# Attention, gated feed-forward and bidirectional gated recurrence trunk in split fp32

A Trainium2 kernel in Tile, and a series of changes to it. Each change is traced through the code, then its result is given.

The kernel runs an attention layer, a feed-forward layer, a gated linear recurrence in both directions and a second feed-forward layer over 256 tokens of 2048 features. Weights other than the gates' stream through the five-slot `raw`, `hi` and `lo` tags; each is split into a rounded float32r part and a remainder, and a product is the sum of three partial products, which `three` and `product` form in PSUM by three matmuls and `blocks` by two, with `evac` adding the two halves. The feed-forward `unit` replaces eight block products by seven on the chunks in `SEVEN`. PE instructions keep the order of the code while the other engines may be reordered within their dependencies; `later` and `step` place small pieces of PE work between the weight matmuls by counting steps. PSUM has two pools of four banks, `acc` for projections and `pm` for everything else, four of the seven products included, and `x_tm` holds the residual stream by token.

## The inputs

The reference program's inputs, by name, type and shape:

~~~text
x: float32 [1, 256, 2048]
norm_mix: float32 [2, 2048]
norm_ffn: float32 [2, 2048]
attn_w_qkv: float32 [1, 2048, 3072]
attn_q_gain: float32 [1, 128]
attn_k_gain: float32 [1, 128]
attn_w_o: float32 [1, 2048, 2048]
rnn_w_in: float32 [1, 2048, 4096]
rnn_conv_w: float32 [1, 4, 2048]
rnn_conv_b: float32 [1, 2048]
rnn_w_a: float32 [1, 2, 8, 256, 256]
rnn_b_a: float32 [1, 2, 2048]
rnn_w_i: float32 [1, 2, 8, 256, 256]
rnn_b_i: float32 [1, 2, 2048]
rnn_lambda: float32 [1, 2, 2048]
rnn_w_out: float32 [1, 2048, 2048]
ffn_w_gate: float32 [2, 2048, 5632]
ffn_w_up: float32 [2, 2048, 5632]
ffn_w_down: float32 [2, 5632, 2048]
~~~

## The kernel

This version passes the check below.

~~~python
from contextlib import ExitStack
from functools import partial
import numpy as np
import concourse.bacc as bacc
import concourse.bass as bass
import concourse.tile as tile
from concourse import mybir
from concourse._compat import with_exitstack
from concourse.bass_utils import run_bass_kernel_spmd
F32 = mybir.dt.float32
F32R = mybir.dt.float32r
AF = mybir.ActivationFunctionType
ALU = mybir.AluOpType
AX = mybir.AxisListType
P = 128
S = 256
D = 2048
KT = D // P
NQ = 16
NKV = 4
GROUP = NQ // NKV
NBLK = 8
DFF = 5632
PARTS = [16, 16, 12]
UNIT = 4
SEVEN = (0, 4)
HALF = 8
CHUNK = HALF * P
WIDE = 512
NW = D // WIDE
COMMON = {"nsq", "ssq", "nm", "nr", "rsq_s"}
EPS = 1e-6
LRU_C = 8.0
GRID_W = 64
WARM = 11
FIRST = 26
ONES = 22
NORM = 9
SPREAD = 22
ROTATE = (6, 10, 14, 18)
KEYS = (52, 55, 58, 61)
VALUE = 30
USUAL = (17, 22, 17, 8, 9)
LATE = ((10, 23, 15, 13, 9), (5, 15, 17, 9, 5))
GATE_BUFS = 4
WHEN = (18, 25, 32, 39, 42, 46, 50, 54, 58, 60, 62, 64, 66, 70, 74)
WHEN_LAST = (5, 9, 13, 17, 19, 20, 21, 24, 24, 25, 26, 27, 33, 39, 39)
PK = {}
_o = 0
for _n, _w in (
    ("norm_mix", 32), ("gains", 2), ("norm_ffn", 32), ("conv_w", 64), ("conv_b", 16),
    ("b_a", 32), ("b_i", 32), ("lam", 32),
):
    PK[_n] = _o
    _o += _w
PKW = _o
PK0 = 34
AXES = [64 * a + 32 * h + f for h in range(2) for a in range(2) for f in range(32)]
@with_exitstack
def trunk(ctx, tc, w, out):
    nc = tc.nc
    act, dve, pool, pe, sync = nc.scalar, nc.vector, nc.gpsimd, nc.tensor, nc.sync
    cst = ctx.enter_context(tc.tile_pool(name="cst", bufs=1))
    wp = ctx.enter_context(tc.tile_pool(name="wp", bufs=3))
    xp = ctx.enter_context(tc.tile_pool(name="xp", bufs=16))
    tp = ctx.enter_context(tc.tile_pool(name="tp", bufs=2))
    scope = [tp]
    ps_a = ctx.enter_context(tc.tile_pool(name="ps_a", bufs=4, space=bass.MemoryType.PSUM))
    ps_m = ctx.enter_context(tc.tile_pool(name="ps_m", bufs=4, space=bass.MemoryType.PSUM))
    uid = [0]
    def nm(s):
        uid[0] += 1
        return f"{s}_{uid[0]}"
    def tmp(tag, shape=(P, S), dt=F32, bufs=2):
        pl = tp if tag in COMMON else scope[-1]
        return pl.tile(list(shape), dt, tag=tag, name=nm(tag), bufs=bufs)
    newest = {}
    def follow(i, j):
        tc.add_manual_dep(
            i.ins, j.ins.name,
            mybir.DependencyInfo(mybir.DependencyClass.NoSync, mybir.DependencyReason.DATA),
            reason="order",
        )
    def load_half(src, pieces=1, then=None):
        raw = wp.tile([P, CHUNK], F32, tag="raw", name=nm("raw"), bufs=5)
        hi = wp.tile([P, CHUNK], F32R, tag="hi", name=nm("hi"), bufs=5)
        lo = wp.tile([P, CHUNK], F32R, tag="lo", name=nm("lo"), bufs=5)
        newest["load"] = sync.dma_start(out=raw.rearrange("p (a b) -> p a b", a=src.shape[1]), in_=src)
        for i in range(pieces):
            sl = slice(i * CHUNK // pieces, (i + 1) * CHUNK // pieces)
            if i == pieces - 1 and then:
                then()
            newest["cast"] = act.copy(hi[:, sl], raw[:, sl])
            dve.tensor_tensor(lo[:, sl], raw[:, sl], hi[:, sl].bitcast(F32), ALU.subtract)
        return hi, lo
    def load_seven(srcs):
        raw, hi, lo = ([wp.tile([P, 2, WIDE], dt, tag=t, name=nm(t), bufs=5) for _ in range(2)]
                       for t, dt in (("raw", F32), ("hi", F32R), ("lo", F32R)))
        for r, src in zip(raw, srcs):
            sync.dma_start(out=r, in_=src)
        sums, hs, ls = (tmp(t, (P, 4, WIDE), dt, bufs=1) for t, dt in (("ws", F32), ("wsh", F32R), ("wsl", F32R)))
        (b11, b21), (b12, b22) = ([r[:, j, :] for j in range(2)] for r in raw)
        t1, t3, t2, t4 = (sums[:, i, :] for i in range(4))
        act.copy(hi[0], raw[0])
        dve.tensor_tensor(lo[0], raw[0], hi[0][:].bitcast(F32), ALU.subtract)
        for o, x, y in ((t1, b11, b12), (t3, b12, b22), (t2, t1, b22), (t4, t2, b21)):
            dve.tensor_tensor(o, x, y, ALU.add)
        act.copy(hi[1][:, 1, :], b22)
        dve.tensor_tensor(lo[1][:, 1, :], b22, hi[1][:, 1, :].bitcast(F32), ALU.subtract)
        for i in range(2):
            sl = slice(2 * i, 2 * i + 2)
            act.copy(hs[:, sl, :], sums[:, sl, :])
            dve.tensor_tensor(ls[:, sl, :], sums[:, sl, :], hs[:, sl, :].bitcast(F32), ALU.subtract)
        got = {f"t{n}": (hs[:, i, :], ls[:, i, :]) for i, n in enumerate((1, 3, 2, 4))}
        for n, i, j in (("b11", 0, 0), ("b21", 0, 1), ("b22", 1, 1)):
            got[n] = hi[i][:, j, :], lo[i][:, j, :]
        return got
    def halves(src):
        return [src[:, a : a + HALF, :] for a in range(0, KT, HALF)]
    def pairs(src):
        return [src[c] for c in range(src.shape[0])]
    def out_order(src, late=1):
        groups = [pairs(src[g]) for g in range(NW)]
        return sum([g[:-late] for g in groups[:2]] + [g[-late:] for g in groups[:2]] + groups[2:], [])
    def ffn_order(l):
        at = np.cumsum([0] + PARTS) // UNIT
        units = []
        for i in range(at[-1]):
            both = [(w[f"w_gate{l}"][i, c], w[f"w_up{l}"][i, c]) for c in range(KT // 2)]
            units.append(sum(([b] if c in SEVEN else list(b) for c, b in enumerate(both)), []))
        seq = sum(units[: at[1]], [])
        for p in range(len(PARTS)):
            more = units[at[p + 1] : at[p + 2]] if p + 1 < len(PARTS) else []
            down = w[f"w_down{l}_{p}"]
            seq += sum(more[:1], []) + (sum(map(pairs, down), []) if more else out_order(down, UNIT // 2)) + sum(more[1:], [])
        return seq
    order = [w["w_k"][i] for i in range(2 * KT // 4)]
    order += sum((halves(w["w_qv"][h % 20]) for h in range(NQ, NQ + 20)), [])
    order += out_order(w["w_o"]) + ffn_order(0)
    for b in range(-1, NBLK):
        xin = range(2 * b + 2, 2 * b + 4) if b + 1 < NBLK else []
        yin = range(KT + 2 * b, KT + 2 * b + 2) if b >= 0 else []
        both = [halves(w["w_in"][c]) for c in (*xin, *yin)]
        order += sum(zip(*both), ()) if b < 0 else sum(both, [])
    order += out_order(w["w_out"]) + ffn_order(1)
    taken = [0]
    def half():
        n = taken[0]
        taken[0] += 1
        if n == 0:
            return load_half(order[n], 2, partial(load_x, 0, 4))
        if n < KT // 2 and n % 2 == 0:
            load_x(2 * n, 4)
        if n == KT // 2 - 2:
            load_tables()
        got = (load_seven if isinstance(order[n], tuple) else load_half)(order[n])
        if n == KT // 2 + 1:
            follow(sync.dma_start(out=x_tm, in_=w["xt"]), newest["load"])
        if n in (KT // 2 + 2, KT // 2 + 3):
            token_squares(n - KT // 2 - 2)
        return got
    def narrow():
        hi, lo = half()
        return [(hi[:, i * P : (i + 1) * P], lo[:, i * P : (i + 1) * P]) for i in range(HALF)]
    clock = [0]
    waiting = []
    def later(delay, fn):
        waiting.append((clock[0] + delay, fn))
    def step():
        clock[0] += 1
        due = [i for i, (t, _) in enumerate(waiting) if t <= clock[0]]
        if due:
            waiting.pop(due[0])[1]()
    def flush():
        while waiting:
            waiting.pop(0)[1]()
    def new_acc():
        return ps_a.tile([P, 2 * S], F32, tag="acc", name=nm("acc"))
    TURNED = ((0, 0), (0, 1), (1, 1), (1, 0))
    def blocks(acc, wt, xs, k0, total=KT):
        for i in range(0, len(wt), 2):
            last = k0 + i + 2 == total
            for n, (j, part) in enumerate(TURNED):
                k, w, stop = k0 + i + j, wt[i + j][part], last and n == 3
                if part:
                    pe.matmul(acc[:, S:], w, xs[k][:, :S], start=False, stop=stop)
                else:
                    pe.matmul(acc, w, xs[k], start=(k == 0), stop=stop)
                if n % 2:
                    step()
    def project(xs):
        acc = new_acc()
        for k0 in range(0, len(xs), HALF):
            blocks(acc, narrow(), xs, k0, len(xs))
        return acc
    def three(o, hi, lo, x, start, stop):
        pe.matmul(o, hi, x[:, :S], start=start, stop=False)
        pe.matmul(o, hi, x[:, S:], start=False, stop=False)
        pe.matmul(o, lo, x[:, :S], start=False, stop=stop)
    def project_sums(xs, n):
        banks = [new_acc() for _ in range(n)]
        for k0 in range(0, KT, HALF):
            wts = [narrow() for _ in banks]
            for i in range(0, HALF, HALF // n):
                for bank, wt in zip(banks, wts):
                    for k in range(k0 + i, k0 + i + HALF // n):
                        three(bank[:, :S], *wt[k - k0], xs[k], k == 0, k == KT - 1)
                        step()
        return [(bank[:, :S], bank[:, S:]) for bank in banks]
    def block(xs, k, a):
        return tuple(xs[k][:, s + a * P : s + (a + 1) * P] for s in (0, S))
    def product(o, x, wt, start, stop):
        (xh, xl), (wh, wl) = x, wt
        pe.matmul(o, xh, wh, start=start, stop=False)
        pe.matmul(o, xl, wh, start=False, stop=False)
        step()
        pe.matmul(o, xh, wl, start=False, stop=stop)
        step()
    def wide(accs, xs, k0, total, fresh=None):
        hi, lo = half()
        fresh = fresh or (k0 == 0, k0 == 0)
        for j in range(CHUNK // WIDE):
            k = k0 + j
            wh, wl = (t[:, j * WIDE : (j + 1) * WIDE] for t in (hi, lo))
            for a in range(2):
                product(accs[a], block(xs, k, a), (wh, wl), j == 0 and fresh[a], k == total - 1)
    def wide_project(xs, total):
        accs = [new_acc() for _ in range(2)]
        for k0 in range(0, total, 2):
            wide(accs, xs, k0, total)
        return accs
    def add_residual(g, accs, norm, store=False):
        for a in range(2):
            o = x_tm[:, a, g * WIDE : (g + 1) * WIDE]
            dve.tensor_tensor(o, o, accs[a], ALU.add)
            if store:
                sync.dma_start(out=out[:, a, g * WIDE : (g + 1) * WIDE], in_=o)
        if norm is not None:
            norm.add(g)
    def groups(xs, total, ready, between, done):
        front = [[new_acc() for _ in range(2)] for _ in range(2)]
        for accs in front:
            for k0 in range(0, ready, 2):
                wide(accs, xs, k0, total)
        between()
        for g in range(NW):
            for k0 in range(ready, total, 2) if g < 2 else ():
                wide(front[g], xs, k0, total)
            done(g, front[g] if g < 2 else wide_project(xs, total))
    def output(xs, norm, close):
        def between():
            flush()
            close()
        groups(xs, KT, KT - 2, between, partial(add_residual, norm=norm))
        norm.finish()
    def evac(acc, tag):
        t = tmp(tag, bufs=4)
        act.copy(t, acc[:, S:])
        dve.tensor_tensor(t, acc[:, :S], t, ALU.add)
        return t
    def split(dst, src):
        dve.tensor_copy(dst[:, :S], src)
        dve.tensor_tensor(dst[:, S:], src, dst[:, :S].bitcast(F32), ALU.subtract)
    x_tm = cst.tile([P, 2, D], F32, tag="x", name="x")
    ident = cst.tile([P, P], F32, tag="ident", name="ident")
    pk = cst.tile([P, PKW], F32, tag="pk", name="pk")
    at = ctx.enter_context(ExitStack())
    ap = at.enter_context(tc.tile_pool(name="ap", bufs=2))
    scope.append(ap)
    xq = [ap.tile([P, 4, S], F32, tag=f"xq{k}", name=f"xq{k}", bufs=1) for k in range(KT // 4)]
    cn = ap.tile([P, 2 * S], F32, tag="cn", name="cn", bufs=1)
    ones = cst.tile([P, P], F32, tag="ones", name="ones")
    act.dma_start(out=pk[:, :PK0], in_=w["pk"][:, :PK0])
    pool.memset(ones, 1.0)
    idle = ps_m.tile([P, P], F32, tag="pm", name=nm("pm"))
    for i in range(WARM):
        pe.matmul(idle, ones, ones, start=True, stop=True)
    rope_c, rope_s = cn[:, :S], cn[:, S:]
    def col(name, i):
        o = PK[name] + i
        return pk[:, o : o + 1]
    def turn_blocks(src, engines, own=None):
        turned = tmp("turned", (P, 2, WIDE), bufs=1)
        own = tmp("hid", (P, 2, WIDE), bufs=1) if own is None else own
        dve.transpose(turned, src)
        t = own.rearrange("p a (b c) -> p (a b) c", c=S)
        for i in range(4):
            of = turned[32 * i : 32 * i + 32].rearrange("p a (k j c) -> p k a j c", k=4, j=4)
            for j in range(4):
                to = t[32 * j : 32 * j + 32].rearrange("p k (a i c) -> p k a i c", a=2, i=4)
                eng = engines[(4 * i + j) % len(engines)]
                (eng.copy if eng is act else eng.tensor_copy)(to[:, :, :, i, :], of[:, :, :, j, :])
        return t
    class Norm:
        def __init__(self, gname, gofs):
            self.g = (gname, gofs)
            self.xs = []
            self.ss = tmp("ssq", (P, 2, NW))
            self.forms = {}
        def scale(self, src):
            k = len(self.xs)
            g = col(self.g[0], self.g[1] + k)
            t = xp.tile([P, 2 * S], F32R, tag="xg", name=nm("xg"), bufs=16)
            act.activation(t[:, :S], src, AF.Copy, scale=g)
            dve.scalar_tensor_tensor(t[:, S:], src, g, t[:, :S].bitcast(F32), ALU.mult, ALU.subtract)
            self.xs.append(t)
        def square(self, g, a):
            sq = tmp("nsq", (P, WIDE), bufs=1)
            o = x_tm[:, a, g * WIDE : (g + 1) * WIDE]
            return act.activation(sq, o, AF.Square, accum_out=self.ss[:, a, g : g + 1])
        def add(self, g):
            self.turn(g)
            for a in range(2):
                self.square(g, a)
        def turn(self, g):
            t = turn_blocks(x_tm[:, :, g * WIDE : (g + 1) * WIDE], (act, pool))
            for k in range(4):
                self.scale(t[:, k, :])
            for i in range(2):
                if self.g[0] == "norm_ffn" and 2 * g + i in SEVEN:
                    self.form(2 * g + i, t[:, 2 * i : 2 * i + 2, :])
        def form(self, c, src):
            v, t = tmp("fv", (P, 2, S), bufs=1), tmp("fw", (P, 4, P), bufs=1)
            for j in range(2):
                act.activation(v[:, j, :], src[:, j, :], AF.Copy, scale=col(self.g[0], self.g[1] + 2 * c + j))
            (a11, a21), (a12, a22) = ([v[:, j, a * P : (a + 1) * P] for a in range(2)] for j in range(2))
            for i, x, y, op in (
                (0, a21, a22, ALU.subtract), (1, a11, a21, ALU.subtract),
                (2, t[:, 0, :], a11, ALU.subtract), (3, a12, t[:, 2, :], ALU.add),
            ):
                pool.tensor_tensor(t[:, i, :], x, y, op)
            hi, lo = (tmp(f"f{n}", (P, 4, P), F32R, bufs=len(SEVEN)) for n in "hl")
            act.copy(hi, t)
            dve.tensor_tensor(lo, t, hi[:].bitcast(F32), ALU.subtract)
            self.forms[c] = [(hi[:, i, :], lo[:, i, :]) for i in range(4)]
        def mean(self):
            ms = tmp("nm", (P, 2))
            dve.tensor_reduce(ms, self.ss, AX.X, ALU.add)
            return ms
        def finish(self):
            ms = self.mean()
            dve.tensor_scalar(ms, ms, 1.0 / D, EPS, ALU.mult, ALU.add)
            self.r = rsqrt(ms, "nr")
        def spread(self):
            dg, pst = tmp("dg", bufs=1), ps_m.tile([P, 2 * S], F32, tag="pm", name=nm("pm"))
            for a in range(2):
                sl = slice(a * P, a * P + P)
                dve.tensor_scalar(dg[:, sl], ident, self.r[:, a : a + 1], None, ALU.mult)
                pe.matmul(pst[:, sl], ones, dg[:, sl], start=True, stop=True)
            self.row = tmp("row", bufs=1)
            act.copy(self.row, pst[:, :S])
    def rsqrt(v, tag):
        shape = v.shape
        r = tmp(tag, shape)
        t = tmp("rsq_t" if shape[1] == S else "rsq_s", shape)
        table_act(t, v, AF.Ln)
        table_act(r, t, AF.Exp, scale=-0.5)
        dve.tensor_tensor(t, v, r, ALU.mult)
        dve.scalar_tensor_tensor(t, t, -0.5, r, ALU.mult, ALU.mult)
        dve.scalar_tensor_tensor(r, t, 1.5, r, ALU.add, ALU.mult)
        return r
    prev = [None]
    def table_op(i):
        if prev[0] is not None:
            follow(i, prev[0])
        prev[0] = i
    def table_act(*a, **k):
        table_op(act.activation(*a, **k))
    def ln_exp_tables():
        table_op(act.preload_act_table_set("natural_log_exp_and_others"))
    ln_exp_tables()
    n0 = Norm("norm_mix", 0)
    def load_x(k0, n):
        a = k0 % 4
        sync.dma_start(out=xq[k0 // 4][:, a : a + n, :], in_=w["x"][:, k0 : k0 + n, :])
        for k in range(n):
            n0.scale(xq[k0 // 4][:, a + k, :])
    eb = ap.tile([P, S], F32, tag="eb", name="eb", bufs=1)
    ebt = ap.tile([P, 2], F32, tag="ebt", name="ebt", bufs=1)
    gq = ap.tile([P, 1], F32, tag="gq", name="gq", bufs=1)
    rope = []
    r_t = []
    def token_squares(g):
        for i in range(NW):
            follow(n0.square(2 * g + i // 2, i % 2), newest["cast"])
    def load_tables():
        sync.dma_start(out=cn, in_=w["cn"][:, : 2 * S])
        sync.dma_start(out=ident, in_=w["cn"][:, 2 * S :])
        dve.tensor_scalar(gq, col("gains", 0), float(P) ** -0.5, None, ALU.mult)
        tabs = [ap.tile([P, S], F32, tag=f"rope{k}", name=f"rope{k}", bufs=1) for k in range(2)]
        for t, src in zip(tabs, (rope_c, rope_s)):
            act.activation(t, src, AF.Copy, scale=gq)
        for src in (rope_c, rope_s):
            act.activation(src, src, AF.Copy, scale=col("gains", 1))
        rope.extend([tabs, (rope_c, rope_s)])
    def first_rms():
        ms = n0.mean()
        dve.tensor_scalar(ebt, ms, EPS / D, EPS * EPS, ALU.mult, ALU.add)
        dg = eb
        for a in range(2):
            dve.tensor_scalar(dg[:, a * P : (a + 1) * P], ident, ebt[:, a : a + 1], None, ALU.mult)
        dve.tensor_scalar(ms, ms, 1.0 / D, EPS, ALU.mult, ALU.add)
        r_t.append(rsqrt(ms, "rt0"))
        keys_values()
        def over_tokens():
            pst = ps_m.tile([P, 2 * S], F32, tag="pm", name=nm("pm"))
            for a in range(2):
                sl = slice(a * P, a * P + P)
                pe.matmul(pst[:, sl], ones, dg[:, sl], start=True, stop=True)
            act.copy(eb, pst[:, :S])
        later(ONES, over_tokens)
    k_acc = [new_acc() for _ in range(NKV)]
    for i in range(2 * KT // 4):
        wt = narrow()
        for j in range(2):
            blocks(k_acc[2 * (i % 2) + j], wt[4 * j : 4 * j + 4], n0.xs, 4 * (i // 2))
    later(FIRST, first_rms)
    def rope_sum(y, tabs, dst, eng=pool):
        c, s = tabs
        b = tmp("hb")
        for i in range(2):
            j = 1 - i
            eng.tensor_tensor(b[64 * j : 64 * j + 64], y[64 * i : 64 * i + 64], s[64 * i : 64 * i + 64], ALU.mult)
        eng.tensor_tensor(dst, y, c, ALU.mult)
        eng.tensor_tensor(dst, dst, b, ALU.add)
    def key(h, acc):
        y = evac(acc, "hy")
        sq = tmp("hsq" if h < 2 else "hq")
        pair = tmp("pr", (P, 2, S)) if h % 2 == 0 else None
        kf.extend([pair[:, i, :] for i in range(2)] if pair is not None else [])
        def rotate():
            act.activation(sq, y, AF.Square)
            rope_sum(y, rope[1], kf[h], dve)
        def stage():
            pst = ps_m.tile([P, 2 * S], F32, tag="pm", name=nm("pm"))
            pe.matmul(pst[:, :S], ones, sq, start=True, stop=True)
            v = tmp("fg")
            dve.scalar_tensor_tensor(v, pst[:, :S], 1.0 / P, eb, ALU.mult, ALU.add)
            dve.tensor_tensor(kf[h], kf[h], rsqrt(v, "fu"), ALU.mult)
            split(kT[h], kf[h])
        later(ROTATE[h], rotate)
        later(KEYS[h], stage)
    kf = []
    kT, vt = [], []
    def keys_values():
        kv = [ap.tile([P, 2, 2 * S], F32R, tag=f"xq{k}", name=f"kv{k}", bufs=1) for k in range(KT // 4)]
        kT.extend(kv[h // 2][:, h % 2, :] for h in range(NKV))
        vt.extend(kv[2 + h // 2][:, h % 2, :].rearrange("p (a b d) -> p a b d", a=2, b=2) for h in range(NKV))
    for h in range(NKV):
        key(h, k_acc[h])
    def value(h, acc):
        t = evac(acc, "hy")
        def stage():
            pst = ps_m.tile([P, 2 * S], F32, tag="pm", name=nm("pm"))
            for a in range(2):
                pe.transpose(pst[:, a * P : (a + 1) * P], t[:, a * P : (a + 1) * P], ident)
            for a in range(2):
                src, r = pst[:, a * P : (a + 1) * P], r_t[0][:, a : a + 1]
                act.activation(vt[h][:, 0, a, :], src, AF.Copy, scale=r)
                dve.scalar_tensor_tensor(vt[h][:, 1, a, :], src, r, vt[h][:, 0, a, :].bitcast(F32), ALU.mult, ALU.subtract)
        later(VALUE, stage)
    for h in range(NKV):
        value(h, project(n0.xs))
    sync.dma_start(out=pk[:, PK0:], in_=w["pk"][:, PK0:])
    def attend(h, acc, dst):
        late = h >= NQ - 1
        eng = dve if late else pool
        d_sum, d_sc, d_turn, d_val, d_split = LATE[h - NQ] if h >= NQ - 2 else USUAL
        g = h // GROUP
        y = evac(acc, "hy")
        q = tmp("hq")
        rope_sum(y, rope[0], q, eng)
        qs = tmp("qs", (P, 2 * S), F32R)
        ms = tmp("ms", (P, 2))
        def sums():
            yt = ps_m.tile([P, 2, P], F32, tag="pm", name=nm("pm"))
            for a in range(2):
                pe.transpose(yt[:, a, :], y[:, a * P : (a + 1) * P], ident)
            for a in range(2):
                act.activation(yt[:, a, :], yt[:, a, :], AF.Square, accum_out=ms[:, a : a + 1])
        def scores():
            sc = ps_m.tile([P, 2, S], F32, tag="pm", name=nm("pm"))
            for a in range(2):
                three(sc[:, a, :], qs[:, a * P : (a + 1) * P], qs[:, S + a * P : S + (a + 1) * P], kT[g], True, True)
            v = tmp("hv2", (P, 2))
            dve.scalar_tensor_tensor(v, ms, 1.0 / P, ebt, ALU.mult, ALU.add)
            f = rsqrt(v, "hf2")
            mx = tmp("mx", (P, 2))
            dve.tensor_reduce(mx, sc, AX.X, ALU.max, negate=True)
            dve.tensor_tensor(mx, mx, f, ALU.mult)
            pr = tmp("pr", (P, 2, S))
            sm = tmp("sm", (P, 2))
            for a in range(2):
                o = slice(a, a + 1)
                table_act(pr[:, a, :], sc[:, a, :], AF.Exp, bias=mx[:, o], scale=f[:, o], accum_out=sm[:, o])
            rs = tmp("rs", (P, 2))
            dve.reciprocal(rs, sm)
            for a in range(2):
                eng.tensor_scalar(pr[:, a, :], pr[:, a, :], rs[:, a : a + 1], 1.0, ALU.mult, ALU.mult)
            def turn():
                pt = ps_m.tile([P, 2, S], F32, tag="pm", name=nm("pm"))
                for b in range(2):
                    for a in range(2):
                        pe.transpose(pt[:, b, a * P : (a + 1) * P], pr[:, a, b * P : (b + 1) * P], ident)
                pT = tmp("pT", (P, 2, 2 * S), F32R)
                act.copy(pT[:, :, :S], pt)
                dve.tensor_tensor(pT[:, :, S:], pt, pT[:, :, :S].bitcast(F32), ALU.subtract)
                def values():
                    po = ps_m.tile([P, 2 * S], F32, tag="pm", name=nm("pm"))
                    for b in range(2):
                        three(po[:, :S], vt[g][:, 0, b, :], vt[g][:, 1, b, :], pT[:, b, :], b == 0, b == 1)
                    split(dst, po[:, :S])
                later(d_val, values)
            later(d_turn, turn)
        later(d_split, partial(split, qs, q))
        later(d_sum, sums)
        later(d_sc, scores)
    def act_four():
        return xp.tile([P, UNIT, 2 * S], F32R, tag="act", name=nm("act"), bufs=5)
    def act_tiles(n):
        return [t[:, i, :] for t in [act_four() for _ in range(n // UNIT)] for i in range(UNIT)]
    o_t = act_tiles(NQ)
    for h in range(NQ):
        attend(h, project(n0.xs), o_t[h])
    cs = cst.tile([P, 32], F32, tag="cs", name="cs")
    ncs = cst.tile([P, 32], F32, tag="ncs", name="ncs")
    def decay_constants():
        lam = pk[:, PK["lam"] : PK["lam"] + 32]
        e, s, s2, q = (tmp(f"lr{i}", (P, 32), bufs=1) for i in range(4))
        dve.tensor_scalar(s, lam, -1.0, None, ALU.mult)
        dve.tensor_tensor(e, lam, s, ALU.max)
        table_act(e, e, AF.Exp, scale=-1.0)
        dve.tensor_scalar(s2, e, 2.0, None, ALU.add)
        dve.reciprocal(s2, s2)
        dve.tensor_tensor(e, e, s2, ALU.mult)
        dve.tensor_tensor(s2, e, e, ALU.mult)
        dve.tensor_scalar(q, s2, 2.0 / 15.0, 2.0 / 13.0, ALU.mult, ALU.add)
        for d in (11, 9, 7, 5, 3, 1):
            dve.tensor_tensor(q, q, s2, ALU.mult)
            dve.tensor_scalar(q, q, 2.0 / d, None, ALU.add)
        dve.tensor_tensor(q, q, e, ALU.mult)
        dve.scalar_tensor_tensor(q, s, 0.0, q, ALU.max, ALU.add)
        dve.tensor_scalar(cs, q, LRU_C, None, ALU.mult)
        dve.tensor_scalar(ncs, q, -LRU_C, None, ALU.mult)
    ft = []
    def begin_ffn():
        scope.pop()
        ft.append(ExitStack())
        scope.append(ft[0].enter_context(tc.tile_pool(name="fp", bufs=2)))
    def end_attention():
        decay_constants()
        at.close()
        begin_ffn()
    nf = Norm("norm_ffn", 0)
    output(o_t, nf, end_attention)
    def ffn(norm, nxt):
        def bank():
            return ps_m.tile([P, 2 * S], F32, tag="pm", name=nm("pm"))
        def unit():
            xs, r = norm.xs, [norm.r[:, a : a + 1] for a in range(2)]
            m1, p5, p7, p6 = (bank() for _ in range(4))
            c11, c21, c12, c22 = (new_acc() for _ in range(4))
            for c in range(KT // 2):
                if c not in SEVEN:
                    wide((c11, c21), xs, 2 * c, KT, (False, False))
                    wide((c12, c22), xs, 2 * c, KT, (False, c == 1))
                    continue
                wt, first, end = half(), c == SEVEN[0], c == SEVEN[-1]
                n1, n3, n2, n4 = norm.forms[c]
                a11, a12, a22 = block(xs, 2 * c, 0), block(xs, 2 * c + 1, 0), block(xs, 2 * c + 1, 1)
                for o, x, y in ((m1, a11, "b11"), (p5, n1, "t1"), (p7, n3, "t3"), (p6, n2, "t2")):
                    product(o, x, wt[y], first, end)
                for o, x, y in ((c21, a22, "t4"), (c11, a12, "b21"), (c12, n4, "b22")):
                    product(o, x, wt[y], first, False)
                if end:
                    base, v, u, x = (tmp(f"e{i}", (P, 2 * S), bufs=1) for i in range(4))
                    act.copy(base, m1)
                    dve.tensor_tensor(u, base, p6, ALU.add)
                    dve.tensor_tensor(v, u, p5, ALU.subtract)
                    dve.tensor_tensor(u, u, p7, ALU.add)
                    dve.tensor_tensor(x, u, p5, ALU.subtract)
            h = tmp("hid", (P, 2, 2 * S), bufs=1)
            for o, y, b in ((base, base, c11), (u, u, c21)):
                dve.tensor_tensor(o, y, b, ALU.add)
            for a, (o, y, b) in enumerate(((base, v, c12), (u, x, c22))):
                table_act(o, o, AF.Silu, scale=r[a])
                dve.tensor_tensor(h[:, a, :], b, y, ALU.subtract)
                dve.scalar_tensor_tensor(h[:, a, :], h[:, a, :], r[a], o, ALU.mult, ALU.mult)
            t, ht = act_four(), turn_blocks(h, (act,), h)
            act.copy(t[:, :, :S], ht)
            dve.tensor_tensor(t[:, :, S:], ht, t[:, :, :S].bitcast(F32), ALU.subtract)
            return [t[:, k, :] for k in range(UNIT)]
        hid = sum((unit() for _ in range(PARTS[0] // UNIT)), [])
        for p in range(len(PARTS)):
            last = p == len(PARTS) - 1
            cur = hid
            hid = [] if last else unit()
            if last:
                groups(cur, PARTS[p], PARTS[p] - UNIT, lambda: None, partial(add_residual, norm=nxt, store=nxt is None))
            else:
                for g in range(NW):
                    add_residual(g, wide_project(cur, PARTS[p]), None)
                hid += sum((unit() for _ in range(PARTS[p + 1] // UNIT - 1)), [])
        if nxt is not None:
            nxt.finish()
        scope.pop()
        ft.pop().close()
    nr = Norm("norm_mix", KT)
    ffn(nf, nr)
    rt = ctx.enter_context(ExitStack())
    scope.append(rt.enter_context(tc.tile_pool(name="rp", bufs=2)))
    later(SPREAD, nr.spread)
    def conv_branch(ct, bank):
        acc, run = bank
        b = tmp("cb", (P, S + 4))
        pool.memset(b[:, 0:2], 0.0)
        pool.memset(b[:, S + 2 : S + 4], 0.0)
        dve.tensor_tensor(b[:, 2 : S + 2], acc, nr.row, ALU.mult)
        xc = tmp("xc", bufs=4)
        act.activation(run, b[:, 0:S], AF.Identity, bias=col("conv_b", ct), scale=col("conv_w", ct))
        for k in range(1, 4):
            o = xc if k == 3 else run
            dve.scalar_tensor_tensor(o, b[:, k : k + S], col("conv_w", KT * k + ct), run, ALU.mult, ALU.add)
        xs = tmp("xs", (P, 2 * S), F32R, bufs=4)
        split(xs, xc)
        return xc, xs
    def gelu_branch(ct):
        acc, y = project_sums(nr.xs, 1)[0]
        if ct >= KT - 2:
            y = tmp("gl")
        dve.tensor_tensor(y, acc, nr.row, ALU.mult)
        return y
    gate_w = {}
    def load_gates(n):
        if n >= 4 * NBLK:
            return
        b, g = divmod(n, 4)
        lo = tmp("glo", (P, 4, P), F32R, bufs=GATE_BUFS)
        hi = tmp("ghi", (P, 4, P), F32R, bufs=GATE_BUFS)
        raw = tmp("graw", (P, 4, P), bufs=2)
        sync.dma_start(out=raw, in_=w["w_gates"][b, :, 4 * g : 4 * g + 4, :])
        act.copy(hi, raw)
        pool.tensor_tensor(lo, raw, hi[:].bitcast(F32), ALU.subtract)
        gate_w[n] = hi, lo
    class Block:
        def __init__(self, b):
            self.b = b
            self.eng = pool if b < NBLK - 1 else dve
            self.xcs, self.ys = [], []
            self.gate, self.th, self.hs = {}, {}, {}
        def gelu(self):
            for y in self.ys:
                table_act(y, y, AF.Gelu_apprx_tanh)
        def gates(self, g):
            b = self.b
            hi, lo = gate_w.pop(4 * b + g)
            pst = ps_m.tile([P, 2 * S], F32, tag="pm", name=nm("pm"))
            for j in range(2):
                o = pst[:, j * S : (j + 1) * S]
                for k in range(2):
                    m = 2 * k + j
                    x = self.xcs[k][1]
                    three(o, hi[:, m, :], lo[:, m, :], x, k == 0, k == 1)
            load_gates(4 * b + g + GATE_BUFS)
            for j in range(2):
                bias = col("b_a" if g < 2 else "b_i", (g % 2) * KT + 2 * b + j)
                sg = tmp(f"sg{g}")
                table_act(sg, pst[:, j * S : (j + 1) * S], AF.Sigmoid, bias=bias)
                if g >= 2:
                    pool.tensor_tensor(sg, sg, self.xcs[j][0], ALU.mult)
                else:
                    self.th[g, j] = pst[:, j * S : (j + 1) * S]
                    c = g * KT + 2 * b + j
                    table_act(self.th[g, j], sg, AF.Tanh, scale=cs[:, c : c + 1])
                self.gate[g, j] = sg
        def decay(self, d, j):
            a, th, c = self.gate[d, j], self.th[d, j], d * KT + 2 * self.b + j
            table_act(a, a, AF.Exp, scale=ncs[:, c : c + 1])
            q = tmp("sq", bufs=4)
            act.activation(q, a, AF.Square)
            dve.scalar_tensor_tensor(th, q, 1.0, th, ALU.add, ALU.mult)
        def scan(self, d, j):
            a, th = self.gate[d, j], self.th[d, j]
            table_act(th, th, AF.Sqrt)
            dve.tensor_tensor(th, th, self.gate[2 + d, j], ALU.mult)
            h = tmp("h", bufs=4)
            if d == 0:
                dve.tensor_tensor_scan(h, a, th, 0.0, ALU.mult, ALU.add)
            else:
                dve.tensor_tensor_scan(h[:, ::-1], a[:, ::-1], th[:, ::-1], 0.0, ALU.mult, ALU.add)
                self.eng.tensor_tensor(self.hs[j], self.hs[j], h, ALU.add)
            self.hs.setdefault(j, h)
        def finish(self, j):
            y = self.ys[j]
            dve.tensor_tensor(y, self.hs[j], y, ALU.mult)
            split(g_t[2 * self.b + j], y)
    g_t = act_tiles(KT)
    units = [(d, j) for j in range(2) for d in range(2)]
    blk = nxt = None
    for b in range(-1, NBLK):
        blk, nxt = nxt, Block(b + 1) if b + 1 < NBLK else None
        if blk:
            work = [partial(blk.gates, g) for g in range(4)]
            work += [partial(blk.decay, *u) for u in units]
            work += [partial(blk.scan, *u) for u in units]
            work += [blk.gelu] + [partial(blk.finish, j) for j in range(2)]
            when = WHEN if nxt else WHEN_LAST
            for t, fn in zip(when, work):
                later(t, fn)
        if nxt:
            banks = [] if blk else project_sums(nr.xs, 2)
            nxt.xcs = [
                conv_branch(2 * b + 2 + i, banks[i] if banks else project_sums(nr.xs, 1)[0]) for i in range(2)
            ]
            if not blk:
                for g in range(GATE_BUFS):
                    load_gates(g)
        if blk:
            blk.ys = [gelu_branch(2 * b + i) for i in range(2)]
    def end_recurrence():
        rt.close()
        begin_ffn()
    nf = Norm("norm_ffn", KT)
    output(g_t, nf, end_recurrence)
    ffn(nf, None)
def _tiles(a):
    k, n = a.shape
    return np.ascontiguousarray(a.reshape(k // P, P, n // P, P).transpose(2, 1, 0, 3))
def _wide(a):
    k, n = a.shape
    return np.ascontiguousarray(a.reshape(k // (2 * P), 2, P, n // WIDE, WIDE).transpose(3, 0, 2, 1, 4))
def _feat(a):
    return a.reshape(-1, P).T
def _consts():
    f = np.float32
    nf = P // 4
    freqs = f(10000.0) ** (-np.arange(nf, dtype=f) / f(nf))
    p = np.array(AXES)
    t = np.arange(S)
    axis, half, fr = p // 64, (p % 64) // 32, freqs[p % 32]
    pos = np.where(axis[:, None] == 0, (t // GRID_W)[None, :], (t % GRID_W)[None, :]).astype(f)
    ang = pos * fr[:, None]
    sgn = np.where(half == 0, f(1.0), f(-1.0))[:, None]
    eye = np.eye(P, dtype=f)
    return np.ascontiguousarray(np.concatenate([np.cos(ang), np.sin(ang) * sgn, eye], 1).astype(f))
def kernel(**inp):
    inp = {k: np.asarray(v) for k, v in inp.items()}
    pk = np.concatenate(
        [
            _feat(inp["norm_mix"]), np.stack([inp["attn_q_gain"][0], inp["attn_k_gain"][0]], 1)[AXES],
            _feat(inp["norm_ffn"]), _feat(inp["rnn_conv_w"][0]),
            _feat(inp["rnn_conv_b"][0]), _feat(inp["rnn_b_a"][0]), _feat(inp["rnn_b_i"][0]),
            _feat(inp["rnn_lambda"][0]),
        ],
        1,
    )
    w_qkv = inp["attn_w_qkv"][0]
    heads = np.arange((NQ + NKV) * P).reshape(-1, P)[:, AXES].reshape(-1)
    w_qk, w_v = w_qkv[:, heads], w_qkv[:, (NQ + NKV) * P :]
    w_k = w_qk[:, NQ * P :].reshape(4, 4, P, 2, 2, P).transpose(0, 3, 2, 4, 1, 5)
    w_k = np.ascontiguousarray(w_k).reshape(8, P, HALF, P)
    arr = {
        "x": np.ascontiguousarray(inp["x"][0].reshape(S, KT, P).transpose(2, 1, 0)),
        "xt": np.ascontiguousarray(inp["x"][0].reshape(2, P, D).transpose(1, 0, 2)),
        "pk": np.ascontiguousarray(pk),
        "cn": _consts(),
        "w_qv": _tiles(np.concatenate([w_qk[:, : NQ * P], w_v], 1)),
        "w_k": w_k,
        "w_o": _wide(inp["attn_w_o"][0]),
        "w_in": _tiles(inp["rnn_w_in"][0]),
        "w_out": _wide(inp["rnn_w_out"][0]),
    }
    gates = np.concatenate([inp["rnn_w_a"][0], inp["rnn_w_i"][0]], 0)
    gates = gates.reshape(4, NBLK, 2, P, 2, P).transpose(1, 3, 0, 2, 4, 5)
    arr["w_gates"] = np.ascontiguousarray(gates).reshape(NBLK, P, 16, P)
    for l in range(2):
        for m in ("gate", "up"):
            arr[f"w_{m}{l}"] = _wide(inp[f"ffn_w_{m}"][l])
        r0 = 0
        for p, n in enumerate(PARTS):
            arr[f"w_down{l}_{p}"] = _wide(inp["ffn_w_down"][l][r0 * P : (r0 + n) * P])
            r0 += n
    nc = bacc.Bacc("TRN2", target_bir_lowering=False, num_devices=1)
    w = {n: nc.dram_tensor(f"in_{n}_dram", a.shape, F32, kind="ExternalInput").ap() for n, a in arr.items()}
    out = nc.dram_tensor("out_0_dram", (P, 2, D), F32, kind="ExternalOutput").ap()
    with tile.TileContext(nc, schedule_with_timeline_sim=True) as tc:
        with tc.manual_schedule(engines={mybir.EngineType.PE}):
            trunk(tc, w, out)
    r = run_bass_kernel_spmd(nc, [{f"in_{n}_dram": a for n, a in arr.items()}], core_ids=[0])
    got = np.asarray(r.results[0]["out_0_dram"])
    return np.ascontiguousarray(got.transpose(1, 0, 2)).reshape(1, S, D)
~~~

## The check

Each version is built for the chip and then run in the instruction-level simulator with its race detector on. The run must end, and the outputs must be finite and agree with the reference within bounds. A version can fail by a data race (a PSUM bank conflict among them), a semaphore race, a deadlock, NaN or inf, wrong values, a read of memory that it has not written, or a refusal by the build. The simulator fills memory that was never written with NaN and refuses most reads of bytes that still belong to an earlier tile. Tile gives a tile its slot at its first write; tiles of one tag take their slots in the order in which the code first writes them, while other ready work may be reordered; a deadlock over slots is found when the kernel is built.

## Change 1, to the kernel above

~~~diff
--- before.py
+++ after.py
@@ -313,12 +313,16 @@
             for a in range(2):
                 self.square(g, a)
         def turn(self, g):
-            t = turn_blocks(x_tm[:, :, g * WIDE : (g + 1) * WIDE], (act, pool))
-            for k in range(4):
-                self.scale(t[:, k, :])
             for i in range(2):
+                pst = ps_m.tile([P, 2, S], F32, tag="pm", name=nm("pm"))
+                for j in range(2):
+                    c = g * WIDE + (2 * i + j) * P
+                    for a in range(2):
+                        pe.transpose(pst[:, j, a * P : (a + 1) * P], x_tm[:, a, c : c + P], ident)
+                for j in range(2):
+                    self.scale(pst[:, j, :])
                 if self.g[0] == "norm_ffn" and 2 * g + i in SEVEN:
-                    self.form(2 * g + i, t[:, 2 * i : 2 * i + 2, :])
+                    self.form(2 * g + i, pst)
         def form(self, c, src):
             v, t = tmp("fv", (P, 2, S), bufs=1), tmp("fw", (P, 4, P), bufs=1)
             for j in range(2):
~~~

The change makes `Norm.turn` transpose `x_tm` with `pe.transpose` into `pm` PSUM tiles, which `scale` and `form` then read directly, instead of using `turn_blocks`. Two things are to be checked: whether a `pm` slot can come free each time the fixed PE order reaches these transposes, and whether `pst` holds the layout `scale` and `form` expect and is read only by engines that reach PSUM.

`ps_m` has four `pm` slots, and a call of `turn` takes two, one per `i`. In `output`, `between` runs `flush()` before the first `done`, so all earlier PE writes into `pm` tiles, and their reads, already stand in the code. In `ffn`, `m1`, `p5`, `p7` and `p6` of the last `unit` are read under `if end:`, before `groups` begins. Each `pst` is read by `scale` and, for a `norm_ffn` chunk in `SEVEN`, by `form`; the `xg` slots that `scale` needs were last read by matmuls already passed. No release waits for a later PE instruction.

Transposing `x_tm[:, a, c : c + P]` puts features on partitions and tokens on columns, so `pst[:, j, :]` is feature block 4g + 2i + j over 256 tokens. `scale` counts the same index by `len(self.xs)`, and `form(2 * g + i, pst)` uses `2 * c + j`, again the same. The tile fills one 2 KiB bank. Its readers are `act.activation` and `dve.scalar_tensor_tensor`, each with one PSUM tensor; `pool` reads only `v` and `t` in SBUF. The Trainium skill's page "PSUM — Partial Sum Buffer" permits exactly these readers.

Verdict: it passes the check.

Result: the version passed the check.

## Change 2, to the kernel above

~~~diff
--- before.py
+++ after.py
@@ -33,12 +33,12 @@
 LRU_C = 8.0
 GRID_W = 64
 WARM = 11
-FIRST = 26
-ONES = 22
+FIRST = 41
+ONES = 2
 NORM = 9
-SPREAD = 22
+SPREAD = 26
 ROTATE = (6, 10, 14, 18)
-KEYS = (52, 55, 58, 61)
+KEYS = (42, 45, 48, 51)
 VALUE = 30
 USUAL = (17, 22, 17, 8, 9)
 LATE = ((10, 23, 15, 13, 9), (5, 15, 17, 9, 5))
@@ -156,7 +156,7 @@
         got = (load_seven if isinstance(order[n], tuple) else load_half)(order[n])
         if n == KT // 2 + 1:
             follow(sync.dma_start(out=x_tm, in_=w["xt"]), newest["load"])
-        if n in (KT // 2 + 2, KT // 2 + 3):
+        if KT // 2 + 2 <= n < KT // 2 + 2 + NW:
             token_squares(n - KT // 2 - 2)
         return got
     def narrow():
@@ -252,7 +252,6 @@
             flush()
             close()
         groups(xs, KT, KT - 2, between, partial(add_residual, norm=norm))
-        norm.finish()
     def evac(acc, tag):
         t = tmp(tag, bufs=4)
         act.copy(t, acc[:, S:])
@@ -309,11 +308,13 @@
             o = x_tm[:, a, g * WIDE : (g + 1) * WIDE]
             return act.activation(sq, o, AF.Square, accum_out=self.ss[:, a, g : g + 1])
         def add(self, g):
-            self.turn(g)
             for a in range(2):
                 self.square(g, a)
-        def turn(self, g):
-            t = turn_blocks(x_tm[:, :, g * WIDE : (g + 1) * WIDE], (act, pool))
+            if g == NW - 1:
+                self.finish()
+            self.turn(g, (act, pool) if g < NW - 1 else (dve, act, dve, pool))
+        def turn(self, g, engines):
+            t = turn_blocks(x_tm[:, :, g * WIDE : (g + 1) * WIDE], engines)
             for k in range(4):
                 self.scale(t[:, k, :])
             for i in range(2):
@@ -381,8 +382,8 @@
     rope = []
     r_t = []
     def token_squares(g):
-        for i in range(NW):
-            follow(n0.square(2 * g + i // 2, i % 2), newest["cast"])
+        for a in range(2):
+            follow(n0.square(g, a), newest["cast"])
     def load_tables():
         sync.dma_start(out=cn, in_=w["cn"][:, : 2 * S])
         sync.dma_start(out=ident, in_=w["cn"][:, 2 * S :])
@@ -596,13 +597,13 @@
             cur = hid
             hid = [] if last else unit()
             if last:
+                if nxt is not None:
+                    ln_exp_tables()
                 groups(cur, PARTS[p], PARTS[p] - UNIT, lambda: None, partial(add_residual, norm=nxt, store=nxt is None))
             else:
                 for g in range(NW):
                     add_residual(g, wide_project(cur, PARTS[p]), None)
                 hid += sum((unit() for _ in range(PARTS[p + 1] // UNIT - 1)), [])
-        if nxt is not None:
-            nxt.finish()
         scope.pop()
         ft.pop().close()
     nr = Norm("norm_mix", KT)
@@ -718,6 +719,7 @@
         if blk:
             blk.ys = [gelu_branch(2 * b + i) for i in range(2)]
     def end_recurrence():
+        ln_exp_tables()
         rt.close()
         begin_ffn()
     nf = Norm("norm_ffn", KT)
~~~

The change retimes `first_rms`, `over_tokens`, the key stages and `spread`, spreads `token_squares` over four loads, and moves `finish` ahead of the last `turn`, with earlier table loads. Two things are to be checked: whether all columns of `ssq` are written before `mean` reduces them, and whether what each key `stage` reads from `eb` gives its norm the right value within bounds.

`later(FIRST, first_rms)` is registered after the key blocks. Each further half gives eight steps, so loads 8 to 13 begin at steps 0, 8, 16, 24, 32 and 40. `token_squares` comes with loads 10 to 13 and writes two columns each time, eight in all, the last two before step 41 runs `first_rms`. In `add`, both squares of group 3 precede `self.finish()`, so there too `mean` finds eight written columns.

At step 41 `first_rms` fills all 256 columns of `eb`, there named `dg`, with `ident` scaled by `ebt`. Key 0's `stage` runs at step 42, `over_tokens` replaces `eb` by the broadcast at 43, and keys 1 to 3 read that at 45, 48 and 51. Key 0 therefore reads written data, but zero off the diagonal.

What it lacks there is `ebt`, which is `EPS` times the sum of the token's mean square and `EPS`. To move `v` by one percent, the key's mean square would have to be under a ten-thousandth of the token's. The loss is that of a 1e-6 epsilon and stays within bounds.

Verdict: it passes the check.

Result: the version passed the check.

## Change 3, on top of change 2

~~~diff
--- before.py
+++ after.py
@@ -38,7 +38,7 @@
 NORM = 9
 SPREAD = 26
 ROTATE = (6, 10, 14, 18)
-KEYS = (42, 45, 48, 51)
+KEYS = (46, 49, 52, 55)
 VALUE = 30
 USUAL = (17, 22, 17, 8, 9)
 LATE = ((10, 23, 15, 13, 9), (5, 15, 17, 9, 5))
@@ -156,8 +156,11 @@
         got = (load_seven if isinstance(order[n], tuple) else load_half)(order[n])
         if n == KT // 2 + 1:
             follow(sync.dma_start(out=x_tm, in_=w["xt"]), newest["load"])
-        if KT // 2 + 2 <= n < KT // 2 + 2 + NW:
-            token_squares(n - KT // 2 - 2)
+        g = n - KT // 2 - 2
+        if 0 < g <= NW:
+            follow(newest["cast"], newest["square"])
+        if 0 <= g < NW:
+            token_squares(g)
         return got
     def narrow():
         hi, lo = half()
@@ -383,7 +386,8 @@
     r_t = []
     def token_squares(g):
         for a in range(2):
-            follow(n0.square(g, a), newest["cast"])
+            newest["square"] = n0.square(g, a)
+            follow(newest["square"], newest["cast"])
     def load_tables():
         sync.dma_start(out=cn, in_=w["cn"][:, : 2 * S])
         sync.dma_start(out=ident, in_=w["cn"][:, 2 * S :])
~~~

The change delays the key stages by four steps and adds ordering edges that place each of four weight casts behind the preceding token square. Two things are to be checked: whether the edges between `newest["cast"]` and `newest["square"]` form no cycle with the `x_tm` load and the `raw`, `hi` and `lo` slots, and whether each key `stage` falls after `over_tokens` writes `eb` and before `kT` is read.

`load_half` renews `newest["cast"]`, so loads 10 to 14 form one chain on ScalarE: cast 10, squares 0, cast 11, squares 1, and so on to squares 3 and cast 14. Besides its cast, a square needs `x_tm`, whose DMA follows only the DMA of load 9 and takes no `raw` slot. With five slots per tag, casts 11 to 14 reuse those of loads 6 to 9, freed by casts, subtractions and matmuls that wait for no square. Load 16 waits for cast 11 to free its `raw` slot, but nothing in the chain waits for load 16. Every edge runs forward.

Counted from the end of the key blocks, `first_rms` runs at step 41 and `over_tokens`, two later, writes the broadcast into `eb` at 43. The key stages run at 46, 49, 52 and 55. Value 0's stage, also due at 46, stands behind key 0 in `waiting` and runs at 47. The value projections end at step 64 and head 0's at 80, so its `scores` reads `kT` at step 102, after all four are written.

Verdict: it passes the check.

Result: the version passed the check.

## Change 4, on top of change 1

~~~diff
--- before.py
+++ after.py
@@ -34,11 +34,13 @@
 GRID_W = 64
 WARM = 11
 FIRST = 26
-ONES = 22
+ONES = 12
 NORM = 9
+TURN = 8
+TURN_LAST = 84
 SPREAD = 22
 ROTATE = (6, 10, 14, 18)
-KEYS = (52, 55, 58, 61)
+KEYS = (42, 45, 48, 51)
 VALUE = 30
 USUAL = (17, 22, 17, 8, 9)
 LATE = ((10, 23, 15, 13, 9), (5, 15, 17, 9, 5))
@@ -119,21 +121,20 @@
         return [src[:, a : a + HALF, :] for a in range(0, KT, HALF)]
     def pairs(src):
         return [src[c] for c in range(src.shape[0])]
-    def out_order(src, late=1):
+    def out_order(src):
         groups = [pairs(src[g]) for g in range(NW)]
-        return sum([g[:-late] for g in groups[:2]] + [g[-late:] for g in groups[:2]] + groups[2:], [])
+        return groups[0][:-1] + groups[1][:-1] + groups[0][-1:] + groups[1][-1:] + sum(groups[2:], [])
     def ffn_order(l):
         at = np.cumsum([0] + PARTS) // UNIT
         units = []
         for i in range(at[-1]):
             both = [(w[f"w_gate{l}"][i, c], w[f"w_up{l}"][i, c]) for c in range(KT // 2)]
             units.append(sum(([b] if c in SEVEN else list(b) for c, b in enumerate(both)), []))
-        seq = sum(units[: at[1]], [])
+        seq = units[: at[1]]
         for p in range(len(PARTS)):
             more = units[at[p + 1] : at[p + 2]] if p + 1 < len(PARTS) else []
-            down = w[f"w_down{l}_{p}"]
-            seq += sum(more[:1], []) + (sum(map(pairs, down), []) if more else out_order(down, UNIT // 2)) + sum(more[1:], [])
-        return seq
+            seq += more[:1] + [pairs(w[f"w_down{l}_{p}"][g]) for g in range(NW)] + more[1:]
+        return sum(seq, [])
     order = [w["w_k"][i] for i in range(2 * KT // 4)]
     order += sum((halves(w["w_qv"][h % 20]) for h in range(NQ, NQ + 20)), [])
     order += out_order(w["w_o"]) + ffn_order(0)
@@ -229,29 +230,23 @@
         for k0 in range(0, total, 2):
             wide(accs, xs, k0, total)
         return accs
-    def add_residual(g, accs, norm, store=False):
+    def add_residual(g, accs, norm):
         for a in range(2):
             o = x_tm[:, a, g * WIDE : (g + 1) * WIDE]
             dve.tensor_tensor(o, o, accs[a], ALU.add)
-            if store:
-                sync.dma_start(out=out[:, a, g * WIDE : (g + 1) * WIDE], in_=o)
         if norm is not None:
             norm.add(g)
-    def groups(xs, total, ready, between, done):
+    def output(xs, ready, norm, close):
         front = [[new_acc() for _ in range(2)] for _ in range(2)]
         for accs in front:
             for k0 in range(0, ready, 2):
-                wide(accs, xs, k0, total)
-        between()
+                wide(accs, xs, k0, KT)
+        flush()
+        close()
         for g in range(NW):
-            for k0 in range(ready, total, 2) if g < 2 else ():
-                wide(front[g], xs, k0, total)
-            done(g, front[g] if g < 2 else wide_project(xs, total))
-    def output(xs, norm, close):
-        def between():
-            flush()
-            close()
-        groups(xs, KT, KT - 2, between, partial(add_residual, norm=norm))
+            if g < 2:
+                wide(front[g], xs, ready, KT)
+            add_residual(g, front[g] if g < 2 else wide_project(xs, KT), norm)
         norm.finish()
     def evac(acc, tag):
         t = tmp(tag, bufs=4)
@@ -279,18 +274,6 @@
     def col(name, i):
         o = PK[name] + i
         return pk[:, o : o + 1]
-    def turn_blocks(src, engines, own=None):
-        turned = tmp("turned", (P, 2, WIDE), bufs=1)
-        own = tmp("hid", (P, 2, WIDE), bufs=1) if own is None else own
-        dve.transpose(turned, src)
-        t = own.rearrange("p a (b c) -> p (a b) c", c=S)
-        for i in range(4):
-            of = turned[32 * i : 32 * i + 32].rearrange("p a (k j c) -> p k a j c", k=4, j=4)
-            for j in range(4):
-                to = t[32 * j : 32 * j + 32].rearrange("p k (a i c) -> p k a i c", a=2, i=4)
-                eng = engines[(4 * i + j) % len(engines)]
-                (eng.copy if eng is act else eng.tensor_copy)(to[:, :, :, i, :], of[:, :, :, j, :])
-        return t
     class Norm:
         def __init__(self, gname, gofs):
             self.g = (gname, gofs)
@@ -309,7 +292,7 @@
             o = x_tm[:, a, g * WIDE : (g + 1) * WIDE]
             return act.activation(sq, o, AF.Square, accum_out=self.ss[:, a, g : g + 1])
         def add(self, g):
-            self.turn(g)
+            later(TURN_LAST if self.g[0] == "norm_ffn" and g == NW - 1 else TURN, partial(self.turn, g))
             for a in range(2):
                 self.square(g, a)
         def turn(self, g):
@@ -556,7 +539,7 @@
         at.close()
         begin_ffn()
     nf = Norm("norm_ffn", 0)
-    output(o_t, nf, end_attention)
+    output(o_t, KT - 2, nf, end_attention)
     def ffn(norm, nxt):
         def bank():
             return ps_m.tile([P, 2 * S], F32, tag="pm", name=nm("pm"))
@@ -590,7 +573,14 @@
                 table_act(o, o, AF.Silu, scale=r[a])
                 dve.tensor_tensor(h[:, a, :], b, y, ALU.subtract)
                 dve.scalar_tensor_tensor(h[:, a, :], h[:, a, :], r[a], o, ALU.mult, ALU.mult)
-            t, ht = act_four(), turn_blocks(h, (act,), h)
+            turned, t = tmp("turned", (P, 2, 2 * S), bufs=1), act_four()
+            dve.transpose(turned, h)
+            ht = h.rearrange("p a (b c) -> p (a b) c", c=S)
+            for i in range(4):
+                of = turned[32 * i : 32 * i + 32].rearrange("p a (k j c) -> p k a j c", k=UNIT, j=4)
+                for j in range(4):
+                    to = ht[32 * j : 32 * j + 32].rearrange("p k (a i c) -> p k a i c", a=2, i=4)
+                    act.copy(to[:, :, :, i, :], of[:, :, :, j, :])
             act.copy(t[:, :, :S], ht)
             dve.tensor_tensor(t[:, :, S:], ht, t[:, :, :S].bitcast(F32), ALU.subtract)
             return [t[:, k, :] for k in range(UNIT)]
@@ -599,11 +589,13 @@
             last = p == len(PARTS) - 1
             cur = hid
             hid = [] if last else unit()
-            if last:
-                groups(cur, PARTS[p], PARTS[p] - UNIT, lambda: None, partial(add_residual, norm=nxt, store=nxt is None))
-            else:
-                for g in range(NW):
-                    add_residual(g, wide_project(cur, PARTS[p]), None)
+            for g in range(NW):
+                add_residual(g, wide_project(cur, PARTS[p]), nxt if last else None)
+                if last and nxt is None:
+                    sl = slice(g * WIDE, (g + 1) * WIDE)
+                    for a in range(2):
+                        sync.dma_start(out=out[:, a, sl], in_=x_tm[:, a, sl])
+            if not last:
                 hid += sum((unit() for _ in range(PARTS[p + 1] // UNIT - 1)), [])
         if nxt is not None:
             nxt.finish()
@@ -725,7 +717,7 @@
         rt.close()
         begin_ffn()
     nf = Norm("norm_ffn", KT)
-    output(g_t, nf, end_recurrence)
+    output(g_t, KT - 2, nf, end_recurrence)
     ffn(nf, None)
 def _tiles(a):
     k, n = a.shape
~~~

The change defers `turn` through `later`, with its own delay for the last `norm_ffn` group, retimes the key stages, and simplifies the down projection and its load order. Two things are to be checked: whether `turn` at `TURN_LAST` finds `pm` slots that can be released and still precedes the first use of `xs[12]`, and whether `order` matches the sequence of `half` calls.

Group 3 of `nf` queues its `turn` with 84, and no step passes before `unit`. There a chunk in `SEVEN` makes seven products of two steps, 14, and any other chunk two `wide` calls of eight, 16. Chunks 0 to 3 make 62 steps and chunk 4 makes 76; behind it, under `if end:`, stand the reads of `m1`, `p5`, `p7` and `p6`. Step 84 ends the first `wide` of chunk 5, so `pst` waits only for reads whose matmuls have passed. `xs` is the list `norm.xs` itself, and chunk 6, after step 92, is the first to index `xs[12]`. For `nr`, the last `turn` comes at step 8 of `project_sums`, which reaches `xs[12]` after step 24.

`output` takes 7, 7, 1, 1, 8 and 8 halves, which is what `out_order` lists. `at` is 0, 4, 8, 11: four units, then per part one unit (none for the last part), four down groups of 8, 8 or 6 halves, then 3, 2 or 0 units. `more[:1]`, `pairs` and `more[1:]` list them identically. `over_tokens` at step 38 precedes key 0 at 42.

Verdict: it passes the check.

Result: the version passed the check.

## Change 5, on top of change 4

~~~diff
--- before.py
+++ after.py
@@ -37,7 +37,6 @@
 ONES = 12
 NORM = 9
 TURN = 8
-TURN_LAST = 84
 SPREAD = 22
 ROTATE = (6, 10, 14, 18)
 KEYS = (42, 45, 48, 51)
@@ -201,12 +200,10 @@
     def project_sums(xs, n):
         banks = [new_acc() for _ in range(n)]
         for k0 in range(0, KT, HALF):
-            wts = [narrow() for _ in banks]
-            for i in range(0, HALF, HALF // n):
-                for bank, wt in zip(banks, wts):
-                    for k in range(k0 + i, k0 + i + HALF // n):
-                        three(bank[:, :S], *wt[k - k0], xs[k], k == 0, k == KT - 1)
-                        step()
+            for bank in banks:
+                for k, (hi, lo) in enumerate(narrow(), k0):
+                    three(bank[:, :S], hi, lo, xs[k], k == 0, k == KT - 1)
+                    step()
         return [(bank[:, :S], bank[:, S:]) for bank in banks]
     def block(xs, k, a):
         return tuple(xs[k][:, s + a * P : s + (a + 1) * P] for s in (0, S))
@@ -217,14 +214,13 @@
         step()
         pe.matmul(o, xh, wl, start=False, stop=stop)
         step()
-    def wide(accs, xs, k0, total, fresh=None):
+    def wide(accs, xs, k0, total, begun=False):
         hi, lo = half()
-        fresh = fresh or (k0 == 0, k0 == 0)
         for j in range(CHUNK // WIDE):
             k = k0 + j
             wh, wl = (t[:, j * WIDE : (j + 1) * WIDE] for t in (hi, lo))
             for a in range(2):
-                product(accs[a], block(xs, k, a), (wh, wl), j == 0 and fresh[a], k == total - 1)
+                product(accs[a], block(xs, k, a), (wh, wl), k == 0 and not begun, k == total - 1)
     def wide_project(xs, total):
         accs = [new_acc() for _ in range(2)]
         for k0 in range(0, total, 2):
@@ -292,7 +288,7 @@
             o = x_tm[:, a, g * WIDE : (g + 1) * WIDE]
             return act.activation(sq, o, AF.Square, accum_out=self.ss[:, a, g : g + 1])
         def add(self, g):
-            later(TURN_LAST if self.g[0] == "norm_ffn" and g == NW - 1 else TURN, partial(self.turn, g))
+            later(TURN, partial(self.turn, g))
             for a in range(2):
                 self.square(g, a)
         def turn(self, g):
@@ -549,8 +545,8 @@
             c11, c21, c12, c22 = (new_acc() for _ in range(4))
             for c in range(KT // 2):
                 if c not in SEVEN:
-                    wide((c11, c21), xs, 2 * c, KT, (False, False))
-                    wide((c12, c22), xs, 2 * c, KT, (False, c == 1))
+                    for accs in ((c11, c21), (c12, c22)):
+                        wide(accs, xs, 2 * c, KT, begun=accs[0] is c11 or c > 1)
                     continue
                 wt, first, end = half(), c == SEVEN[0], c == SEVEN[-1]
                 n1, n3, n2, n4 = norm.forms[c]
~~~

The change gives every `turn` the delay `TURN`, runs the banks of `project_sums` one after another, and replaces `fresh` in `wide` with `begun`. Two things are to be checked: whether the last group's `turn` can obtain a `pm` slot while `m1`, `p5`, `p7` and `p6` are in use, and whether the first matmul into each of `c11`, `c21`, `c12` and `c22` carries `start=True`.

`add` queues the `turn` of group 3 of `nf` with `TURN`, 8 steps, and no `step` runs before `unit`. Chunk 0 is in `SEVEN`; its first four products write `m1`, `p5`, `p7` and `p6` and so take all four `pm` slots. Each product steps twice, so the eighth step follows the last matmul of chunk 0 into `p6` and runs `turn`, whose first `pe.transpose` into `pst` needs a fifth slot. The four banks are read only under `if end:`, after their matmuls of chunk 4, and the fixed PE order puts those behind the transpose. The transpose waits for a slot, the slot for the reads, the reads for matmuls behind the transpose. Nothing can move.

`c21`, `c11` and `c12` get `first` as True at chunk 0. `c22` is first written by `wide` at chunk 1, where k is 2, so `k == 0 and not begun` is False. By the Trainium skill's page "PSUM — Partial Sum Buffer" it would add onto stale data wherever the written bit is set. That fault needs a run; the slot circle is met first, while the kernel is built.

Verdict: it deadlocks.

Result: the version deadlocked.

~~~text
DeadlockException: Deadlock detected!
Tile hi_693_3295 (needed by I-3298, InstTensorCopy from kernel.py::94) is waiting for a slot of tag 'hi' of pool 'wp' (bufs=5); all of that tag's slots are held by hi_670_3176, hi_671_3177, hi_684_3241, hi_687_3259, hi_690_3277.
Tile pm_677_3209 (needed by I-3210, InstMatmult from kernel.py::300) is waiting for a slot of tag 'pm' of pool 'ps_m' (bufs=4); all of that tag's slots are held by pm_660_3166, pm_661_3167, pm_662_3168, pm_663_3169.
Tile raw_714_3401 (needed by I-3404, InstDMACopy from kernel.py::89) is waiting for a slot of tag 'raw' of pool 'wp' (bufs=5); all of that tag's slots are held by raw_692_3294, raw_695_3312, raw_698_3330, raw_701_3348, raw_702_3349.
[cut]
~~~
